# A change to a kernel

A Trainium2 kernel in raw Bass for eight cores. Each change is traced through the code before it is run; then its result is given, and at the end why.

## The inputs

From the reference program:

~~~python
D_MODEL = 1024
BATCH = 8
SEQ = 2048
DEPTH = 2
DEC_BATCH = 128
DEC_SEQ = 4
PAST_LEN = 16384
PAGE_SIZE = 128
EXPAND = 2
D_MIX = EXPAND * D_MODEL
D_A = D_MIX // 2
D_B = D_MIX - D_A
N_HEADS_A = 8
HEAD_DIM_A = D_A // N_HEADS_A
N_HEADS_B = 8
CONV_A_W = 31
CONV_B_W = 3
D_IN = 3 * D_A + 4 * D_B
RMS_EPS = 1e-6
LN_EPS = 1e-5
kernel_name = "hybrid_conformer_shortconv_decode_step"
def setup_inputs(seed: int = 0) -> dict:
    key = jax.random.key(seed)
    ks = jax.random.split(key, 14)
    f32 = jnp.float32
    x_prompt = jax.random.normal(ks[0], (BATCH, SEQ, D_MODEL), f32)
    x_sample = jax.random.normal(ks[1], (DEC_BATCH, DEC_SEQ, D_MODEL), f32)
    state_conv_a = 0.5 * jax.random.normal(ks[2], (DEPTH, DEC_BATCH, CONV_A_W - 1, D_A), f32)
    state_conv_b = 0.5 * jax.random.normal(ks[3], (DEPTH, DEC_BATCH, CONV_B_W - 1, D_B), f32)
    norm_g = 1.0 + 0.02 * jax.random.normal(ks[4], (DEPTH, D_MODEL), f32)
    w_in = jax.random.normal(ks[5], (DEPTH, D_MODEL, D_IN), f32) * D_MODEL ** -0.5
    conv_a_w = jax.random.normal(ks[6], (DEPTH, CONV_A_W, D_A), f32) * CONV_A_W ** -0.5
    conv_a_b = 0.01 * jax.random.normal(ks[7], (DEPTH, D_A), f32)
    ln_a_g = 1.0 + 0.02 * jax.random.normal(ks[8], (DEPTH, D_A), f32)
    ln_a_b = 0.01 * jax.random.normal(ks[9], (DEPTH, D_A), f32)
    conv_b_w = jax.random.normal(ks[10], (DEPTH, CONV_B_W, D_B), f32) * CONV_B_W ** -0.5
    w_out = jax.random.normal(ks[11], (DEPTH, D_MIX, D_MODEL), f32) * D_MIX ** -0.5
    final_g = 1.0 + 0.02 * jax.random.normal(ks[12], (D_MODEL,), f32)
    return {"x_prompt": x_prompt, "x_sample": x_sample,
            "state_conv_a": state_conv_a, "state_conv_b": state_conv_b,
            "norm_g": norm_g, "w_in": w_in, "conv_a_w": conv_a_w, "conv_a_b": conv_a_b,
            "ln_a_g": ln_a_g, "ln_a_b": ln_a_b, "conv_b_w": conv_b_w, "w_out": w_out,
            "final_g": final_g}
~~~

## The kernel

This version passes the check below. Parts that the changes do not touch are left out, as marked.

~~~python
from contextlib import ExitStack
import numpy as np
import concourse.bass as bass
import concourse.mybir as mybir
from concourse.bass_utils import run_bass_kernel_spmd
F32 = mybir.dt.float32
BF16 = mybir.dt.bfloat16
AF = mybir.ActivationFunctionType
ALU = mybir.AluOpType
N_CORES = 8
D = 1024
DEPTH = 2
SEQ = 2048
NS = 16
DS = 4
NSD = NS * DS
T = SEQ + NSD
KC = 8
WA = 31
WB = 3
RMS_EPS = 1e-6
LN_EPS = 1e-5
BLOCKS = [(0, 424), (424, 424), (848, 424), (1272, 424), (1696, 416)]
NB = len(BLOCKS)
BW = 424
NPL = SEQ - BLOCKS[-1][0]
NW = 10
HP = 16
HQ = NPL // 2
QN = SEQ // 2
UQ = HP + QN
UHN = (WA - 1) * NS
USW = NS * (WA - 1 + DS)
NM = 4
NT = 8
RW = BW + 4 * (NM - 1)
NR = 2
NSQ = 4
VHN = (WB - 1) * NS
VSW = NS * (WB - 1 + DS)
A, B = "A", "B"
class Rot:
    def __init__(self, ids):
        self.ids = list(ids)
        self.i = 0
    def next(self):
        v = self.ids[self.i % len(self.ids)]
        self.i += 1
        return v
def weight_order():
    order, at = [], {}
    for l in range(DEPTH):
        for j in range(8):
            at[A, l, j] = len(order)
            order += [("in", l, c) for c in (8 + j, j, 16 + j)]
            if j == 4:
                at["out", l, 0] = len(order)
                order += [("out", l, k) for k in range(4)]
        for j in range(8):
            at[B, l, j] = len(order)
            order += [("in", l, c) for c in (48 + j, 24 + j, 32 + j, 40 + j)]
            if j in (0, 3, 7):
                o = {0: 1, 3: 2, 7: 3}[j]
                at["out", l, o] = len(order)
                order += [("out", l, 4 * o + k) for k in range(4)]
    return order, at
W_ORDER, W_AT = weight_order()
def weight_user():
    user = {}
    for (kind, l, n), i in W_AT.items():
        if kind == A:
            for k, what in enumerate(("gate", "val", "z")):
                user[i + k] = (what, 8 * l + n, NB - 1)
        elif kind == B:
            for k, what in enumerate(("bz", "bg", "bc", "bh")):
                user[i + k] = (what, 8 * l + n, NB - 1)
        else:
            for k in range(4):
                user[i + k] = ("out", 4 * l + n, NB - 1, KC - 1)
    return user
W_USER = weight_user()
def weight_slots():
    slot, before, n = [], [], 0
    spare = {}
    for l in range(DEPTH):
        for j in (4, 5):
            for k in range(4):
                spare[W_AT[B, l, j] + k] = NW + 4 * (j - 4) + k
        for k in range(2):
            spare[W_AT["out", l, 3] + k] = NW + 8 + k
    held = {}
    for i in range(len(W_ORDER)):
        if i in spare:
            s = spare[i]
        else:
            s, n = n % NW, n + 1
        slot.append(s)
        before.append(held.get(s))
        held[s] = i
    return slot, before
W_SLOT, W_BEFORE = weight_slots()
W_COUNT = [W_SLOT[:i + 1].count(s) for i, s in enumerate(W_SLOT)]
def plan():
    out = []
    th, tt, d2, ac, rr, banks = Rot(range(2)), Rot(range(2)), Rot(range(2)), Rot(range(2)), Rot(range(3)), Rot(range(8))
    w = {"loaded": 0, "dead": 0}
    def add(what, *key, at=None):
        out.append((what, key, at))
    def wload(n, gate=None):
        for _ in range(n):
            i = w["loaded"]
            if i < len(W_ORDER) and (W_BEFORE[i] is None or W_BEFORE[i] < w["dead"]):
                add("wload", w["loaded"], at=gate)
                w["loaded"] += 1
    def wneed(i):
        wload(i - w["loaded"])
    def squares(n, b):
        for kp in range(4):
            add("sq", n, b, kp)
    def sums(n, b, bank):
        for kp in range(4):
            add("ss", n, b, kp, at=bank)
    def root(n, b):
        add("rr", n, b, at=rr.next())
    def stats(n, b, bank):
        squares(n, b)
        sums(n, b, bank)
        root(n, b)
    def apply(n, b, ks=range(KC)):
        for k in ks:
            add("ha", n, b, k)
    def final(b, ks, split=False):
        for k in ks:
            if split:
                add("fscale", b, k)
                add("fmul", b, k)
            else:
                add("fin", b, k)
            if k % 2:
                add("ystore", b, k // 2)
    def norm(n, b, ks):
        if n < DEPTH:
            apply(n, b, ks)
        else:
            final(b, ks)
    def conv(h, p, bk):
        for half in range(2):
            add("conv", h, p, half, at=bk[half])
        for half in range(2):
            add("cast", h, p, half, at=bk[half])
    bd = {}
    def mean(h, b, bank):
        add("mean", h, b, at=bank)
        add("d2", h, b, at=(bank, d2.next()))
        bd[h, b] = bank
    def var(h, b, bank):
        add("var", h, b, at=bank)
    def rstd(h, b, bank):
        add("rstd", h, b, at=(bank, 2 if b == NB - 1 else b % 2))
    tt_of = {}
    def norm_tt(h, b):
        tt_of[h, b] = tt.next()
        add("tt", h, b, at=(bd[h, b], tt_of[h, b]))
    def silu(h, b):
        add("silu", h, b, at=tt_of[h, b])
    def y(h, b):
        add("y", h, b, at=tt_of[h, b])
    th_of = {}
    def tanh(h, b, bank):
        th_of[h, b] = th.next()
        add("tanh", h, b, at=(bank, th_of[h, b]))
    def glu(h, b, bank):
        add("u", h, b, at=(bank, th_of[h, b]))
        add("copy", h, b)
    def pipe(at, b, cur, prev, prev2):
        tail = cur is None and b == 3
        if at == 0 and tail:
            var(prev, 4, 7)
            rstd(prev, 4, 7)
        if at == 1:
            if b == 3 and prev is not None and not tail:
                var(prev, 4, 7)
            if b == 1 and prev is not None:
                bk = (1, 7) if cur is not None else (6, 7)
                for i in range(2):
                    var(prev, 2 + i, bk[i])
                for i in range(2):
                    rstd(prev, 2 + i, bk[i])
            if b == 4 and cur is not None:
                for i in range(2):
                    var(cur, i, 2 + i)
                for i in range(2):
                    rstd(cur, i, 2 + i)
                if prev is not None:
                    rstd(prev, 4, 7)
            if b == 3 and cur is not None:
                conv(cur, 0, (4, 5))
            if b == 0 and prev is not None:
                conv(prev, 1, (4, 5))
            if b == 2 and prev is not None:
                conv(prev, 2, (6, 7))
            if b == 0 and prev is not None and prev != 0:
                y(prev, 0)
                y(prev, 1)
            if b == 2 and prev is not None:
                y(prev, 2)
                y(prev, 3)
            if b == 4 and cur is None:
                y(prev, 4)
        if at == 2:
            if b == 0 and prev is not None:
                mean(prev, 2, 4)
            if b == 2 and prev is not None:
                mean(prev, 4, 6)
            if b == 3 and cur is not None:
                mean(cur, 0, 4)
            if b == 1 and prev is not None:
                norm_tt(prev, 2)
                norm_tt(prev, 3)
            if b == 4 and cur is not None:
                norm_tt(cur, 0)
                norm_tt(cur, 1)
            if tail:
                norm_tt(prev, 4)
        if at == 3:
            if b == 0 and prev is not None:
                mean(prev, 3, 5)
            if b == 3 and cur is not None:
                mean(cur, 1, 5)
            if b == 0 and prev2 is not None:
                y(prev2, 4)
            if b == 1 and prev is not None:
                silu(prev, 2)
                silu(prev, 3)
            if b == 4 and cur is not None:
                silu(cur, 0)
                silu(cur, 1)
            if tail:
                silu(prev, 4)
    def late_single(b, prev2):
        if b == 0 and prev2 is not None:
            norm_tt(prev2, 4)
            silu(prev2, 4)
    def out_block(o, b, next_bank, hook=None):
        for m in range(KC):
            bk = next_bank()
            add("out", o, b, m, at=bk)
            add("add", o, b, m, at=bk)
            if hook is not None:
                hook(m)
    def samples(h):
        j = h % 8
        w["dead"] += 3
        if j == 7:
            wload(1)
        add("samp", h, 0)
        wload(1 if j == 7 else 2)
        add("samp", h, 1)
        if j < 7:
            add("hista", h + 1)
    step_banks = ((2, 3, 1), (0, 2, 3), (1, 0, 2), (3, 1, 2), (0, 1, 0))
    def first_head():
        wneed(3)
        bk = [((0, 1, 2), (3, 4, 5))[b % 2] for b in range(NB - 1)]
        def gate(b):
            add("gate", 0, b, at=bk[b][0])
        def value_z(b):
            add("val", 0, b, at=bk[b][1])
            add("z", 0, b, at=bk[b][2])
        def evac(b):
            tanh(0, b, bk[b][0])
            glu(0, b, bk[b][1])
            add("sz", 0, b, at=bk[b][2])
        stats(0, 0, 6)
        add("cw_a", 0)
        add("cw_b")
        add("bias", at=7)
        add("cbias", at=7)
        apply(0, 0)
        gate(0)
        stats(0, 1, 7)
        apply(0, 1)
        value_z(0)
        stats(0, 2, 6)
        apply(0, 2)
        gate(1)
        value_z(1)
        evac(0)
        evac(1)
        add("cmat16")
        add("prep", 0)
        stats(0, 3, 7)
        apply(0, 3)
        gate(2)
        value_z(2)
        stats(0, 4, 6)
        evac(2)
        apply(0, 4, range(4))
        gate(3)
        value_z(3)
        add("hista", 0)
        evac(3)
        wload(1, gate=("u", 0, 3))
        sg, sv, sz = step_banks[4]
        conv(0, 0, (6, 7))
        apply(0, 4, range(4, 8))
        add("hist", 0)
        add("gate", 0, 4, at=sg)
        tanh(0, 4, sg)
        mean(0, 0, 6)
        add("val", 0, 4, at=sv)
        glu(0, 4, sv)
        mean(0, 1, 7)
        add("z", 0, 4, at=sz)
        add("sz", 0, 4, at=sz)
        var(0, 0, 4)
        var(0, 1, 5)
        rstd(0, 0, 4)
        rstd(0, 1, 5)
        add("prep", 1)
        samples(0)
    def a_step(h, b, cur, prev, prev2):
        l, j = divmod(h, 8)
        sg, sv, sz = step_banks[b]
        def extra(at):
            if h == 1 and b == 0:
                if at == 0:
                    norm_tt(0, 0)
                    norm_tt(0, 1)
                elif at == 1:
                    silu(0, 0)
                    silu(0, 1)
                elif at == 2:
                    y(0, 0)
                    y(0, 1)
            if h == 8:
                if b == 0 and at == 2:
                    apply(1, 3, range(5))
                elif b == 0 and at == 3:
                    sums(1, 4, 6)
                    root(1, 4)
                elif b == 1 and at == 2:
                    apply(1, 3, range(5, KC))
                    apply(1, 4, range(2))
                elif b == 2 and at == 2:
                    apply(1, 4, range(2, 6))
                elif b == 3 and at == 0:
                    apply(1, 4, range(6, KC))
        pipe(0, b, cur, prev, prev2)
        extra(0)
        add("gate", h, b, at=sg)
        tanh(h, b, sg)
        pipe(1, b, cur, prev, prev2)
        late_single(b, prev2)
        extra(1)
        add("val", h, b, at=sv)
        glu(h, b, sv)
        pipe(2, b, cur, prev, prev2)
        extra(2)
        add("z", h, b, at=sz)
        add("sz", h, b, at=sz)
        pipe(3, b, cur, prev, prev2)
        extra(3)
        if b == NB - 1:
            samples(h)
        elif b == 2:
            wload((0, 2, 3, 3, 2, 3, 3, 3)[j], gate=("u", h, 2))
    pend = []
    def taps(h, b, acc):
        add("taps", h, b, at=acc)
    def flush():
        while pend:
            h, b = pend.pop(0)
            acc = ac.next()
            taps(h, b, acc)
            add("yb", h, b, at=acc)
    def b_step(h, b, first, mid=None, pre=None):
        l, j = divmod(h, 8)
        last = b == NB - 1
        prev = 8 * l + 7
        if first:
            bz, bg, bc, bh = ((2, 3, 0, 1), (0, 1, 2, 3), (0, 1, 2, 3), (2, 3, 0, 1), (0, 1, 2, 3))[b]
            pipe(0, b, None, prev, prev - 1)
        else:
            bz, bg = banks.next(), banks.next()
        add("bz", h, b, at=bz)
        if b == (2 if j < 4 else 4):
            add("bhist", h)
        if first:
            pipe(1, b, None, prev, prev - 1)
        add("szb", h, b, at=bz)
        if first:
            late_single(b, prev - 1)
        add("bg", h, b, at=bg)
        add("gbz", h, b, at=bg)
        if first:
            pipe(2, b, None, prev, prev - 1)
        if pend and pend[0][1] % 2:
            flush()
        if pre is not None:
            pre()
        if not first:
            bc = banks.next()
        slot = th.next()
        add("bc", h, b, at=bc)
        add("cg", h, b, at=(bc, slot))
        if mid is not None:
            mid()
        if not first:
            bh = banks.next()
        add("bh", h, b, at=bh)
        if first:
            pipe(3, b, None, prev, prev - 1)
        if j > 3 and b in (2, 4):
            add("carry", h, b)
        add("v", h, b, at=(bh, slot))
        if not first:
            flush()
        pend.append((h, b))
        if last and not first:
            flush()
    def last_heads(l):
        o, n = 4 * l + 3, l + 1
        end = n == DEPTH
        wneed(W_AT[B, l, 7] + 8)
        def out_squares(b):
            out_block(o, b, banks.next)
            squares(n, b)
        def sums_root(b):
            sums(n, b, banks.next())
            root(n, b)
        mids = {(4, 2): 0, (5, 2): 1, (6, 4): 2}
        pres = {(5, 3): 0, (6, 3): 1, (7, 4): 2}
        after = {(5, 3): (0, range(3)), (6, 2): (0, range(3, 6)), (6, 3): (0, range(6, 8)), (7, 2): (1, range(3)),
                 (7, 3): (1, range(3, 6)), (4, 4): (1, range(6, 8))}
        for blocks in ((0, 1), (2, 3), (4,)):
            for j in range(4, 8):
                for b in blocks:
                    mid = mids.get((j, b))
                    pre = pres.get((j, b))
                    b_step(8 * l + j, b, False, (lambda: out_squares(mid)) if mid is not None else None,
                           (lambda: sums_root(pre)) if pre is not None else None)
                    if (j, b) in after:
                        norm(n, *after[j, b])
                    if b == NB - 1:
                        w["dead"] += 4
                        wload(4)
        add("bstore", l)
        if end:
            final(2, range(4, KC), True)
            final(2, range(4))
        out_squares(3)
        if not end:
            norm(n, 2, range(4))
        def hook(m):
            if m == 4:
                sums_root(3)
                if end:
                    final(3, range(6, KC), True)
            if m % 2:
                add("sq", n, 4, m // 2)
        out_block(o, 4, banks.next, hook)
        w["dead"] += 4
        if end:
            sums(n, 4, banks.next())
            final(3, range(6))
            root(n, 4)
            final(4, range(KC))
        else:
            norm(n, 2, range(4, KC))
    add("consts")
    wload(1)
    wload(2, gate=("x", 0, 3))
    add("um")
    wload(2)
    b0_rot = ((2, 3, 6, 7, 0, 1), (0, 1, 4, 5, 6, 7, 2, 3), (0, 1, 4, 5, 2, 3), (2, 3, 4, 5, 0, 1), (0, 1, 4, 5, 6, 7, 2, 3))
    out_rot = ((0, 2, 3, 1), (1, 0, 2, 1, 0, 2, 3, 2), (3, 1, 0, 2), (0, 3, 2, 1), (2, 3, 1, 2, 3, 1, 0, 3))
    for l in range(DEPTH):
        for j in range(8):
            h = 8 * l + j
            if h == 0:
                first_head()
                continue
            prev = h - 1 if j else None
            prev2 = h - 2 if j > 1 else None
            wneed(W_AT[A, l, j] + (7 if j == 4 else 3))
            for b in range(NB):
                a_step(h, b, h, prev, prev2)
                if j == 4 and b >= 1:
                    out_block(4 * l, b - 1, Rot(out_rot[b]).next)
                if j == 5 and b == 0:
                    out_block(4 * l, NB - 1, Rot(out_rot[b]).next)
                    w["dead"] += 4
                if b == 0 and j == 0:
                    add("hista", h)
                    add("prep", h)
                if b == 3:
                    add("hist", h)
                    if j + 1 < 8:
                        add("prep", h + 1)
        if l == 0:
            add("histb")
        for j in range(4):
            h = 8 * l + j
            o = {0: 1, 3: 2}.get(j)
            wneed(W_AT[B, l, j] + (8 if o else 4))
            if l == 0 and j == 1:
                add("cw_a", 1)
            if l == 0 and j in (1, 3):
                add("oacopy", j // 2)
            for b in range(NB):
                if j == 0:
                    b_step(h, b, True)
                    if b == NB - 1:
                        w["dead"] += 4
                    wload(4)
                    out_block(4 * l + o, b, Rot(b0_rot[b]).next)
                    if b == 1:
                        add("astore", l)
                    if b % 2:
                        hp, bp = pend.pop(0)
                        acc = ac.next()
                        taps(hp, bp, acc)
                        add("yb", hp, bp, at=acc)
                    elif b == NB - 1:
                        flush()
                else:
                    b_step(h, b, False, (lambda: out_block(4 * l + o, b - 2, banks.next)) if o and b >= 2 else None)
                    if b == NB - 1:
                        w["dead"] += 4
                    wload(4)
            if o and j:
                out_block(4 * l + o, NB - 2, banks.next)
                out_block(4 * l + o, NB - 1, banks.next)
            if o:
                w["dead"] += 4
        last_heads(l)
    return out
PLAN = plan()
SIGNALS = {"taps": lambda h, b: 7 if b == NB - 1 else 3, "rr": lambda n, b: 2, "rstd": lambda h, b: 2,
           "samp": lambda h, half: 6,
           "u": lambda h, b: 5 if b == NB - 1 else 1, "v": lambda h, b: 5 if b == NB - 1 else 2 if h % 8 > 3 else 1}
def counts():
    table, total = {}, {}
    for what, key, _ in PLAN:
        total[what] = total.get(what, 0) + SIGNALS.get(what, lambda *k: 1)(*key)
        table[(what, *key)] = total[what]
    return table
COUNT = counts()
RR_SLOT = {key: at for what, key, at in PLAN if what == "rr"}
RR_BANK = {(key[0], key[1]): at for what, key, at in PLAN if what == "ss"}
D2_SLOT = {key: at[1] for what, key, at in PLAN if what == "d2"}
class Once:
    def __init__(self, engine):
        self.engine = engine
        self.seen = {}
    def wait_ge(self, sem, value):
        if self.seen.get(sem.num, 0) < value:
            self.engine.wait_ge(sem, value)
            self.seen[sem.num] = value
def build_nc():
    nc = bass.Bass("TRN2", target_bir_lowering=False)
    es = ExitStack()
    def din(name, shape, dt=F32):
        return nc.dram_tensor(name, list(shape), dt, kind="ExternalInput").ap()
    def dout(name, shape, dt=F32):
        return nc.dram_tensor(name, list(shape), dt, kind="ExternalOutput").ap()
    xT = din("xT", [128, KC * T])
    w_in_r = din("w_in_r", [DEPTH, 56, 128, 1024])
    w_out_r = din("w_out_r", [DEPTH, 16, 128, 1024])
    cw_a_d = din("cw_a", [128, DEPTH, 8, 2 * NM * NT])
    cw_b_d = din("cw_b", [128, DEPTH, 8, WB])
    vecs_d = din("vecs", [128, 72])
    hist_a_d = din("hist_a", [128, DEPTH, 8, UHN + WA])
    hist_b_d = din("hist_b", [128, DEPTH, 8, (WB - 1) * NS])
    sa_orig = din("sa_orig", [DEPTH, NS, WA - 1, D])
    cmat_d = din("cmat", [128, 160])
    um_d = din("um", [128, 4, 128])
    y_fm = dout("y_fm", [128, KC * T])
    oa_p = dout("oa_p", [128, DEPTH, 8, WA - 1])
    ob_p = dout("ob_p", [128, DEPTH, 8, WB - 1])
    oa_copy = dout("oa_copy", [DEPTH, NS, WA - 1 - DS, D])
    oa_new = dout("oa_new", [128, DEPTH, 8, NSD])
    ob_new = dout("ob_new", [128, DEPTH, 8, NSD])
    def sb(name, shape, dt):
        return es.enter_context(nc.sbuf_tensor(name, list(shape), dt))
    x_sb = sb("x_sb", [128, KC * T], F32)
    h_sb = sb("h_sb", [128, KC, T], BF16)
    y_sb = sb("y_sb", [128, 4, T], BF16)
    ubuf = sb("ubuf", [128, 2, UQ], BF16)
    vsam = sb("vsam", [128, VSW], BF16)
    usam = sb("usam", [128, USW], BF16)
    rep = sb("rep", [128, NR, NT, RW], BF16)
    wsl = sb("wsl", [128, NW, 1024], BF16)
    wc = sb("wc", [128, 2, NM * NT, 32], BF16)
    um = sb("um_sb", [128, 4, 128], BF16)
    sq = sb("sq", [128, NSQ, 2, BW], BF16)
    d2 = sb("d2", [128, 2, BW], BF16)
# ... lines 599 to 621 left out
    psum = es.enter_context(nc.psum_tensor("ps", [128, 8, 512], F32))
# ... lines 623 to 625 left out
    stage_sem = {what: es.enter_context(nc.semaphore("s_" + what)) for what in dict.fromkeys(s[0] for s in PLAN)}
    def dma_sem(name):
        return es.enter_context(nc.semaphore("d_" + name))
# ... lines 629 to 635 left out
    def done(what, *key, less=0):
        return stage_sem[what], COUNT[(what, *key)] - less
    def weight(i):
        return w_in[W_SLOT[i]], 16 * W_COUNT[i]
    def tile_of(i):
        return wsl[:, W_SLOT[i], :] if W_SLOT[i] < NW else spare[W_SLOT[i] - NW]
    def copied(h, p):
        n = 3 * h + p
        return rep_in[n % NR], 128 * (n // NR + 1)
    def bank(i, n):
        return psum[:, i, 0:n]
    def sz_slot(h, b):
        return b if b < NB - 1 else NB - 1 + h % 2
    def szb_slot(h, b):
        return b % 2 + 2 * (h % 2) if h % 8 > 3 and b < NB - 1 else sz_slot(h, b)
    def cols(b):
        return BLOCKS[b]
    def row(b, k):
        c0, n = BLOCKS[b]
        return x_sb[:, KC * c0 + k * n:KC * c0 + (k + 1) * n]
    def two_rows(b, q):
        c0, n = BLOCKS[b]
        return slice(KC * c0 + 2 * q * n, KC * c0 + (2 * q + 2) * n)
    def bias_of(h):
        return cbias[:, h:h + 1]
    def finals(b):
        return [(f, b, k) for k in range(KC) for f in ("fin", "fmul") if (f, b, k) in COUNT]
    def tensor(e):
        pe = Once(e)
        emptied = {}
        def claim(bk):
            if bk in emptied:
                pe.wait_ge(*done(*emptied[bk]))
        def project(i, l, b, bk, what):
            c0, n = cols(b)
            wt = tile_of(i)
            pe.wait_ge(*weight(i))
            claim(bk)
            for k in range(KC):
                pe.wait_ge(*done("ha", l, b, k))
                mm = e.matmul(bank(bk, n), lhsT=wt[:, k * 128:(k + 1) * 128], rhs=h_sb[:, k, c0:c0 + n],
                              start=(k == 0), stop=(k == KC - 1))
            mm.then_inc(stage_sem[what], 1)
        for what, key, at in PLAN:
# ... lines 680 to 691 left out
            elif what == "bias":
# ... lines 693 to 696 left out
                emptied[at] = ("cbias",)
            elif what in ("gate", "val", "z"):
                h, b = key
                l, j = divmod(h, 8)
                project(W_AT[A, l, j] + ("gate", "val", "z").index(what), l, b, at, what)
                emptied[at] = ({"gate": "tanh", "val": "u", "z": "sz"}[what], h, b)
            elif what in ("bz", "bg", "bc", "bh"):
                h, b = key
                l, j = divmod(h, 8)
                project(W_AT[B, l, j] + ("bz", "bg", "bc", "bh").index(what), l, b, at, what)
                emptied[at] = ({"bz": "szb", "bg": "gbz", "bc": "cg", "bh": "v"}[what], h, b)
            elif what == "conv":
                h, p, half = key
                n = HQ if p == 2 else BW
# ... lines 711 to 713 left out
                for m in range(NM):
                    for q in range(4):
                        t, off = 4 * half + q, 4 * (NM - 1 - m)
                        mm = e.matmul(psum[32 * q:32 * q + 32, at, 0:n], lhsT=wc[:, h % 2, NM * t + m, :],
                                      rhs=rep[:, (3 * h + p) % NR, t, off:off + n],
                                      start=(m == 0), stop=(m == NM - 1), tile_position=(0, 32 * q), skip_group_check=True)
                mm.then_inc(stage_sem["conv"], 1)
                emptied[at] = ("cast", h, p, half)
            elif what == "mean":
                h, b = key
                p, single = b // 2, b == NB - 1
# ... lines 725 to 733 left out
                if single:
                    pe.wait_ge(*done("cmat16"))
                    pe.wait_ge(*done("samp", h, 1))
                    mm = e.matmul(psum[:, at, NPL:cols(b)[1]], lhsT=cmat16[:], rhs=cbs[:], start=False, stop=True, skip_group_check=True)
                mm.then_inc(stage_sem["mean"], 1)
                emptied[at] = ("tt", h, b)
            elif what == "var":
# ... lines 741 to 760 left out
    def scalar(e):
        act = Once(e)
        root_free, th_free, sz_free, d2_free = {}, {}, {}, {}
        for what, key, at in PLAN:
# ... lines 765 to 805 left out
            elif what == "tanh":
                h, b = key
                bk, slot = at
                n = cols(b)[1]
                act.wait_ge(*done("gate", h, b))
                if slot in th_free:
                    act.wait_ge(*done(*th_free[slot]))
# ... lines 813 to 831 left out
            elif what == "d2":
                h, b = key
                bk, slot = at
                n = cols(b)[1]
                act.wait_ge(*done("mean", h, b))
                act.wait_ge(*done("cbias"))
                if slot in d2_free:
# ... lines 839 to 841 left out
            elif what == "rstd":
# ... lines 843 to 851 left out
                root_free[slot] = [("tt", h, b)]
            elif what == "silu":
                h, b = key
                n = cols(b)[1]
                act.wait_ge(vecs_in, 16)
                act.wait_ge(*done("tt", h, b))
                e.activation(out=tt_t[:, at, 0:n], in_=tt_t[:, at, 0:n], func=AF.Silu,
                             scale=vecs[:, 32 + h:33 + h], bias=vecs[:, 48 + h:49 + h]).then_inc(stage_sem["silu"], 1)
            elif what == "fscale":
                b, k = key
# ... lines 862 to 865 left out
    def vector(e):
        dve = Once(e)
        tt_free, acc_free = {}, {}
        for what, key, at in PLAN:
# ... lines 870 to 896 left out
            elif what == "prep":
# ... lines 898 to 901 left out
                if h > 1:
                    dve.wait_ge(*done("conv", h - 2, 2, 1))
                if h in (8, 9):
                    for user in ("bc", "bh"):
# ... lines 906 to 948 left out
            elif what == "cast":
                h, p, half = key
                n = HQ if p == 2 else BW
                dve.wait_ge(*done("conv", h, p, half))
                if p:
                    dve.wait_ge(*done("mean", h, 2 * p - 1))
                elif h:
                    dve.wait_ge(*done("mean", h - 1, NB - 1))
                e.tensor_copy(cb[:, half, 0:n], bank(at, n)).then_inc(stage_sem["cast"], 1)
            elif what == "tt":
# ... lines 959 to 969 left out
            elif what == "y":
                h, b = key
                l, j = divmod(h, 8)
                c0, n = cols(b)
                dve.wait_ge(*done("silu", h, b))
                dve.wait_ge(*done("sz", h, b))
                o = 4 * l + j // 4
# ... lines 977 to 1040 left out
                def tap(out, v, k, step):
                    wcol = cw_b[:, l, j, k:k + 1]
                    if k == 0:
                        ins = e.tensor_scalar_mul(out=out, in0=v, scalar1=wcol)
                    else:
                        dve.wait_ge(*done("taps", h, b, less=SIGNALS["taps"](h, b) - step))
                        ins = e.scalar_tensor_tensor(out=out, in0=v, scalar=wcol, in1=out, op0=ALU.mult, op1=ALU.add)
                    ins.then_inc(stage_sem["taps"], 1)
# ... lines 1049 to 1080 left out
    def gpsimd(e):
        pool = Once(e)
        for what, key, at in PLAN:
            if what == "wload":
                i, = key
                where, l, c = W_ORDER[i]
# ... lines 1087 to 1095 left out
                elif W_SLOT[i] >= NW:
                    pool.wait_ge(*done("conv", 8 * l + 7, 2, 1))
                e.dma_start(out=tile_of(i), in_=(w_in_r if where == "in" else w_out_r)[l, c]).then_inc(w_in[W_SLOT[i]], 16)
            elif what == "um":
                pool.wait_ge(x_in[NB - 1][3], 16)
                e.dma_start(out=um[:], in_=um_d).then_inc(um_in, 16)
            elif what == "samp":
# ... lines 1103 to 1125 left out
                if h and half == 0:
                    pool.wait_ge(*done("mean", h - 1, NB - 1))
                e.tensor_tensor(out=cbs[:, t0:t0 + 32], in0=prod[:, 0, :], in1=prod[:, 1, :], op=ALU.add).then_inc(stage_sem["samp"], 1)
            elif what == "fmul":
# ... lines 1130 to 1135 left out
    def sync(e):
# ... lines 1137 to 1140 left out
        for what, key, at in PLAN:
            if what == "copy":
# ... lines 1143 to 1148 left out
                if b % 2 == 0 and 3 * h + p >= NR:
                    hp, pp = divmod(3 * h + p - NR, 3)
                    sp.wait_ge(*done("conv", hp, pp, 1))
                if h == 8 and b == 0:
                    for what in ("bz", "bg", "bc", "bh"):
# ... lines 1154 to 1195 left out
_NC_CACHE = {}
def _get_nc():
    if "nc" not in _NC_CACHE:
        _NC_CACHE["nc"] = build_nc()
    return _NC_CACHE["nc"]
def _prep_shared(norm_g, w_in, conv_a_w, conv_a_b, ln_a_g, ln_a_b, conv_b_w, w_out, final_g):
# ... lines 1202 to 1222 left out
    def pv(v):
        return np.asarray(v, f).reshape(-1, 8, 128).transpose(2, 0, 1).reshape(128, -1)
# ... lines 1225 to 1228 left out
    cmat[:, 128:160] = 0.5 * np.tile(np.repeat(np.eye(16, dtype=f), 2, axis=1), (8, 1))
    return dict(w_in_r=w_in_r, w_out_r=w_out_r, cw_a=cw_a, cw_b=cw_b, vecs=vecs, cmat=cmat, um=um)
def _token_order():
    order = []
    for b in range(0, NB, 2):
        c0 = BLOCKS[b][0]
        c1 = c0 + 2 * BW if b + 1 < NB else SEQ
        order += list(range(c0, c1, 2)) + list(range(c0 + 1, c1, 2))
    return np.asarray(order + list(range(SEQ, T)))
# ... lines 1238 to 1287 left out
~~~

## The check

Each version is built for the chip and then run in the instruction-level simulator with its race detector on. The run must end, and the outputs must be finite and agree with the reference within bounds. A version can fail by a data race, a semaphore race, a deadlock, NaN or inf, wrong values, a read of memory that it has not written, or a refusal by the build. The simulator fills memory that was never written with NaN and refuses most reads of bytes that still belong to an earlier tile.

## Change 1, to the kernel above

~~~diff
--- before.py
+++ after.py
@@ -178,8 +178,32 @@
             var(prev, 4, 7)
             rstd(prev, 4, 7)
         if at == 1:
+            if b == 4 and cur is not None:
+                mean(cur, 1, 5)
+            if b == 1 and prev is not None:
+                mean(prev, 3, 5)
             if b == 3 and prev is not None and not tail:
                 var(prev, 4, 7)
+            if b == 0 and prev is not None and prev != 0:
+                silu(prev, 0)
+                silu(prev, 1)
+            if b == 2 and prev is not None:
+                silu(prev, 2)
+                silu(prev, 3)
+            if b == 4 and cur is None:
+                y(prev, 4)
+        if at == 2:
+            if b == 3 and cur is not None:
+                conv(cur, 0, (4, 5))
+            if b == 0 and prev is not None:
+                conv(prev, 1, (4, 5))
+                if prev != 0:
+                    y(prev, 0)
+                    y(prev, 1)
+            if b == 2 and prev is not None:
+                conv(prev, 2, (6, 7))
+                y(prev, 2)
+                y(prev, 3)
             if b == 1 and prev is not None:
                 bk = (1, 7) if cur is not None else (6, 7)
                 for i in range(2):
@@ -193,48 +217,23 @@
                     rstd(cur, i, 2 + i)
                 if prev is not None:
                     rstd(prev, 4, 7)
-            if b == 3 and cur is not None:
-                conv(cur, 0, (4, 5))
-            if b == 0 and prev is not None:
-                conv(prev, 1, (4, 5))
-            if b == 2 and prev is not None:
-                conv(prev, 2, (6, 7))
-            if b == 0 and prev is not None and prev != 0:
-                y(prev, 0)
-                y(prev, 1)
-            if b == 2 and prev is not None:
-                y(prev, 2)
-                y(prev, 3)
-            if b == 4 and cur is None:
-                y(prev, 4)
-        if at == 2:
+            if tail:
+                norm_tt(prev, 4)
+        if at == 3:
             if b == 0 and prev is not None:
                 mean(prev, 2, 4)
             if b == 2 and prev is not None:
                 mean(prev, 4, 6)
             if b == 3 and cur is not None:
                 mean(cur, 0, 4)
+            if b == 0 and prev2 is not None:
+                y(prev2, 4)
             if b == 1 and prev is not None:
                 norm_tt(prev, 2)
                 norm_tt(prev, 3)
             if b == 4 and cur is not None:
                 norm_tt(cur, 0)
                 norm_tt(cur, 1)
-            if tail:
-                norm_tt(prev, 4)
-        if at == 3:
-            if b == 0 and prev is not None:
-                mean(prev, 3, 5)
-            if b == 3 and cur is not None:
-                mean(cur, 1, 5)
-            if b == 0 and prev2 is not None:
-                y(prev2, 4)
-            if b == 1 and prev is not None:
-                silu(prev, 2)
-                silu(prev, 3)
-            if b == 4 and cur is not None:
-                silu(cur, 0)
-                silu(cur, 1)
             if tail:
                 silu(prev, 4)
     def late_single(b, prev2):
@@ -254,7 +253,7 @@
         if j == 7:
             wload(1)
         add("samp", h, 0)
-        wload(1 if j == 7 else 2)
+        wload(2 if j == 7 else 3)
         add("samp", h, 1)
         if j < 7:
             add("hista", h + 1)
@@ -364,7 +363,7 @@
         if b == NB - 1:
             samples(h)
         elif b == 2:
-            wload((0, 2, 3, 3, 2, 3, 3, 3)[j], gate=("u", h, 2))
+            wload((0, 1, 2, 2, 1, 2, 2, 2)[j], gate=("u", h, 2))
     pend = []
     def taps(h, b, acc):
         add("taps", h, b, at=acc)
~~~

### Trace

1. The hunks, in order.
 - `pipe(1)`, additions: `mean(cur,1,5)` moves from b=3 stage 3 to b=4 stage 1. `mean(prev,3,5)` moves from b=0 stage 3 to b=1 stage 1. These touch bank 5, the d2 slots and `cb`. The `silu` of blocks 0/1 now comes at b=0 stage 1 and that of blocks 2/3 at b=2 stage 1 (`tt_t` slots).
 - `pipe(2)`: receives `conv`, `cast` and `y` of blocks 0 to 3, and the `var`/`rstd` pairs (banks 1, 2, 3, 4, 5, 6, 7, the root slots, the tt slots).
 - `pipe(3)`: receives `mean` for blocks 0, 2 and 4, plus `norm_tt` for blocks 0/1 and 2/3.
 - `samples`: the middle `wload` grows by one. The b=2 `wload` table shrinks by one, except for j=0.

2. Order rule of the program. Every engine walks the single `PLAN` and waits on `COUNT`. A wait on an entry that stands earlier in `PLAN` can always be met, as long as no engine waits on a later one. A wait on a later entry of the same engine cannot be. The places to test are therefore those where a producer, or the reader that frees a buffer, has crossed a user.

3. Means and banks 4, 5. Head h at b=3: `conv(h,0,(4,5))` and its casts at stage 2, then `mean(h,0,4)` at stage 3. At b=4 `mean(h,1,5)` comes at stage 1. Bank 5 was emptied by `("cast", h, 0, 1)`, which is earlier. Next head, b=0 stage 2: `conv(h,1,(4,5))` claims bank 4 and bank 5 through `emptied[at] = ("tt", h, b)`. Those tt entries stand at b=4 stage 3, so they are earlier.

4. `cb`. `cast(h,1)` waits `done("mean", h, 1)`, from b=4 stage 1, against the cast at b=0 stage 2. `cast(h,2)` waits `mean(h,3)`, now b=1 stage 1, against b=2 stage 2. `cast(h+1,0)` waits `mean(h,4)` from b=2 stage 3, against b=3 stage 2. All of these precede the cast.

5. d2, rotation of two. From a head's start the order is mean 0, mean 1, var 0, var 1 (b=4 stage 2), mean 2 (b=0 stage 3), mean 3 (b=1 stage 1), var 2, var 3 (b=1 stage 2), mean 4 (b=2 stage 3), var 4 (b=3 stage 1). No third d2 comes before the var of the first, so at most two slots are live.

6. Variance banks. b=4 stage 2 uses banks 2 and 3. Step b=3 used (3,1,2), so bank 2 holds z until `sz` at b=3 and bank 3 holds the gate until `tanh`; both are earlier. b=1 uses (1,7): bank 1 was z's at b=0, already followed by `sz`, and bank 7 is released by the preceding `rstd(prev2,4,7)`. Root slot 2 is written by `rstd(prev,4)` at b=4 stage 2 and read by `tt(prev,4)` in the next head's `late_single`, before the next slot-2 write. These hold.

7. The tt slots. `tt = Rot(range(2))` and `norm_tt` does `tt_of[h, b] = tt.next()`. By hand:
 - h=1, b=0, `extra(0)`: tt(0,0) takes slot 0 and tt(0,1) slot 1. `extra(1)` gives the silus and `extra(2)` the two y.
 - h=1, b=1, stage 3: tt(0,2) takes slot 0 and tt(0,3) slot 1. At b=2, silu comes at stage 1 and y at stage 2.
 - h=1, b=4, stage 3: tt(1,0) takes slot 0 and tt(1,1) slot 1.
 - h=2, b=0, stage 1: silu(1,0), silu(1,1). No y yet.
 - h=2, b=0, after `pipe(1, ...)`: `late_single(b, prev2)` with prev2=0 does `norm_tt(prev2, 4)`. The next slot is 0.
 - h=2, b=0, stage 2: `conv(1,1)`, then `y(1,0)` at slot 0 and `y(1,1)`.

8. Does anything place `y(1,0)` before tt(0,4)? In the old order `y(prev, 0)` and `y(prev, 1)` stood in `pipe(1)`, immediately ahead of `late_single`. They now stand in `pipe(2)`, after it. `a_step` calls `pipe(1, ...)`, `late_single`, `extra(1)`, val, glu, `pipe(2, ...)`, so the crossing is real. Slot 0 is handed to tt(0,4) while the activated value of (1,0) has not been consumed. tt and y are both branches of `vector`, so on the VectorE queue tt(0,4) comes first.

9. What does VectorE do at tt(0,4)? `vector` keeps `tt_free`; the lines that set and test it (959 to 969, 977 on) are left out. There are two readings. If the tt branch records the reader, as `emptied[at] = ("tt", h, b)` and `root_free[slot] = [("tt", h, b)]` do in the branch that fills the buffer, then slot 0 names ("y",1,0). Its count is 5: y(0,0) to y(0,3) give 4. tt(0,4) then waits for y to reach 5, and the only instruction raising it is behind it on the same in-order queue. The Trainium skill's PSUM page states that the VectorE queue is strict FIFO, so nothing later can pass.

10. The other reading: `tt_free` is filled in the y branch. Then tt(0,4) sees only y(0,2) as the owner of slot 0 and goes ahead. `silu(1,0)`, on ScalarE, writes slot 0 in place. Its only reader-side order toward VectorE is `dve.wait_ge(*done("silu", h, b))` in the y branch, and that comes later. The printed inputs of tt(0,4) are `rstd(0,4)` and its mean, which precede silu(1,0) on ScalarE. Two unordered writes would result, and y(1,0) would use block 4 of head 0. That reading fails as well, as a race or wrong values.

11. Recurrence. The same crossing arises at each b=0 with prev2 set and prev not 0, also in `b_step` with prev=7. At h=9 prev2 is None, so no `late_single` runs there. The later case y(prev2,4) at b=0 stage 3 precedes tt(prev,2) at b=1 stage 3, so it is sound.

12. Tail. At b=3 the order is var and rstd at stage 0, tt at stage 2 and silu at stage 3; at b=4 stage 1 comes `y(prev,4)`. The slots from blocks 2/3 were consumed at b=2 stage 2, so this is in order.

13. Weights. Loads so far: 1+2+2+1=6, then samples(0) adds 3, giving 9, with `dead` 3. The guard `W_BEFORE[i] < w["dead"]` still blocks a slot whose old weight is not retired. For j=1 the sum is 1+3=4, as 2+2 was before. For j=7 it is 2+1+2=5, against 3+1+1. Spare-slot weights (B,l,4) lie beyond twelve entries of B heads and output that share ten slots, so they cannot be reached before conv(8l+7,2,1). No fault here.

14. Weighing. The certain defect is the slot-0 reuse at head 2, block 0. The forecast is that the slot's owner is recorded when tt fills it, as every printed free table does, so VectorE would wait on its own later y and the run would stop. The race of step 10 is the second possibility, depending on the unseen `tt_free` lines. Nothing earlier in the plan was found to fail.

Verdict before the run: it deadlocks (chance of passing: 3 in 100).

### Result

The version deadlocked.

~~~text
DeadlockException: Deadlock detected!
simulate(): machine quiescent with 5 timeline(s) still parked — deadlock:
  Core 0: DVE waits for an instruction of its own.
  Core 0: DVE is stuck at I-11383 (EventSemaphore, just before kernel.py:966): s_y (Sem131) is 4 and must be >= 5. DVE I-11397 (TensorTensor, kernel.py:978) would add 1, but comes 14 instructions after this wait, on the same engine; 75 more instructions would add to it.
  Core 0: PE is stuck at I-675 (EventSemaphore, just before kernel.py:731): s_cast (Sem122) is 8 and must be >= 9. DVE I-11392 (TensorCopy, kernel.py:956) would add 1, but comes 9 instructions after I-11383, where DVE is stuck; 87 more instructions would add to it.
  Core 0: SP is stuck at I-15586 (EventSemaphore, just before kernel.py:1158): s_u (Sem115) is 18 and must be >= 19. DVE I-11389 (TensorScalarPtr, kernel.py:929) would add 1, but comes 6 instructions after I-11383, where DVE is stuck; 125 more instructions would add to it.
  Core 0: ACT is stuck at I-9550 (EventSemaphore, just before kernel.py:857): s_tt (Sem129) is 6 and must be >= 7. DVE I-11384 (TensorScalarPtr, kernel.py:966) would add 1, but comes 1 instruction after I-11383, where DVE is stuck; 73 more instructions would add to it.
  Core 0: PL is stuck at I-14857 (EventSemaphore, just before kernel.py:1097): s_u (Sem115) is 18 and must be >= 21. DVE I-11389 (TensorScalarPtr, kernel.py:929) would add 1, but comes 6 instructions after I-11383, where DVE is stuck; 125 more instructions would add to it.
~~~

## Trying a fix

Steps 8 and 9 found it: `s_y` is 4 because tt(0,4) waits for y(1,0), the fifth, 14 instructions behind. Same slip: at b=2 of `b_step`, `szb` likely waits for `y(prev, 2)`, behind `gbz`. Both y pairs must precede those users; the convs stay late.

~~~diff
--- before.py
+++ after.py
@@ -188,7 +188,12 @@
                 silu(prev, 0)
                 silu(prev, 1)
+                y(prev, 0)
+                y(prev, 1)
             if b == 2 and prev is not None:
                 silu(prev, 2)
                 silu(prev, 3)
+                if cur is None:
+                    y(prev, 2)
+                    y(prev, 3)
             if b == 4 and cur is None:
                 y(prev, 4)
@@ -198,11 +203,9 @@
             if b == 0 and prev is not None:
                 conv(prev, 1, (4, 5))
-                if prev != 0:
-                    y(prev, 0)
-                    y(prev, 1)
             if b == 2 and prev is not None:
                 conv(prev, 2, (6, 7))
-                y(prev, 2)
-                y(prev, 3)
+                if cur is not None:
+                    y(prev, 2)
+                    y(prev, 3)
             if b == 1 and prev is not None:
                 bk = (1, 7) if cur is not None else (6, 7)
~~~

Each y pair now follows its silus, and blocks 0 and 1 are consumed before `late_single` takes a tt slot. In `b_step` both pairs also precede `szb`, which reuses their sz slots. Elsewhere `y(prev, 2)` stays before `sz(h, 2)`. Banks, d2 slots, root slots and weight loads recount in order. The remaining risk lies in left-out waits on work that moved from stage 1 to stage 2. Chance of passing: 85 in 100.

The patched version passed the check.

The run passes with both hunks, so it confirms that the wait for y(1,0) is cured by restoring the order; it was not run on a chip. The patch gives up the later place of `y(prev, 0)` and `y(prev, 1)` wherever `pipe` places them, and of `y(prev, 2)` and `y(prev, 3)` only in `b_step`. That `szb` waits for them, with `gbz` ahead on DVE, is a guess at left-out lines; no run tested that hunk alone.

## Why change 1 failed

The rule is from the code and the message: one engine's stream cannot pass its own unmet wait. A slot's last reader must therefore stand in `PLAN` ahead of the next user of that slot on the same engine. In the starting kernel the two y stood in `pipe(1)`, just ahead of `late_single`, and that order protected the slot.

A chip would hang too: the wait is in DVE's program and its next increment stands behind it.

The trace in hindsight. Step 8 decided it, finding `late_single` between `pipe(1)` and `pipe(2)`; step 9 derived the count that the message shows. Step 9 rested on the left-out `tt_free` lines and guessed from the other tables; the result settles that reading and rules out step 10's.

Step 13's sentence on the guard is true of the plan: `W_BEFORE[i] < w["dead"]` keeps a load from being planned before the old weight is retired; any engine wait for that weight's last use would be in left-out `gpsimd` lines. Its "twelve entries" is an undercount: `weight_order` puts twenty-four (heads B 0 to 3 and two groups of output weights) between the last A head and (B,l,4). The conclusion stands. Its counts recompute: 9 loads after `samples(0)`, 1+3=4 for j=1, 2+1+2=5 for j=7.

Step 11's "in `b_step` with prev=7" is right by the printed code, but the failing run stopped before it. The trace did not follow the sz slots there: for blocks 0 and 2, `szb` takes the slot that the y of the same block still reads, and change 1 put that y behind `szb`. What would have come of it rests on left-out lines. Tail and weights raised no fault in the run of the patched version.

To carry over. When a plan-driven kernel moves a slot's last reader to a later stage, check every helper or entry between the old and new place that takes the next use of a slot it reads, and whether its wait leads to that reader standing behind it, on its own engine or through another engine that waits in turn.
